# A change to a kernel

A Trainium2 kernel in raw Bass. Each change is traced through the code before it is run; then its result is given, and at the end why.

## The inputs

From the reference program:

~~~python
D_MODEL = 2048
BATCH = 1
SEQ = 256
DEPTH = 2
PLE_DIM = 256
POOL_EXPAND = 2
E_POOL = POOL_EXPAND * D_MODEL
POOL_WINDOWS = (2, 4, 8, 16)
N_POOL_GROUPS = len(POOL_WINDOWS)
G_POOL = E_POOL // N_POOL_GROUPS
N_HEADS = D_MODEL // 128
Q_RANK = 512
KV_RANK = 512
NOPE_DIM = 128
ROPE_DIM = 64
V_DIM = 128
QK_DIM = NOPE_DIM + ROPE_DIM
E_MLA = N_HEADS * V_DIM
ROPE_THETA = 10000.0
Q_BLOCK = 128
SM_SCALE = QK_DIM ** -0.5
NEG_INF = -1e30
EPS = 1e-6
N_POOL_LAYERS = (DEPTH + 1) // 2
N_MLA_LAYERS = DEPTH // 2
MLA_IN_DIM = Q_RANK + KV_RANK + ROPE_DIM + E_MLA
DEPTH_2 = 1
MEM_LEN = 256
HEAD_DIM = 64
A_WIDTH = 3 * D_MODEL // 8
A_HEADS = A_WIDTH // HEAD_DIM
A_PATTERNS = ((128, 1), (512, 4), (2048, 16))
B_WIDTH = D_MODEL // 4
B_HEADS = B_WIDTH // HEAD_DIM
BLOCK_Q = 128
C_HEADS = 4
C_VW = 3 * D_MODEL // 8
C_DV = C_VW // C_HEADS
C_DK = C_DV // 2
C_KW = C_HEADS * C_DK
C_GATE_RANK = 16
C_GATE_TAU = 16.0
C_CHUNK = 64
MIX_WIDTH = A_WIDTH + B_WIDTH + C_VW
def setup_inputs(seed=0):
    out = dict(first_inputs(seed))
    for name, value in second_inputs(seed + 1).items():
        if name != "x":
            out[name + "_2"] = value
    return out
def setup_inputs(seed=0):
    import zlib
    import numpy as np
    out = dict(_drawn_inputs(seed))
    spreads = {}
    factors = {'pool_scale': 2.949,
     'mla_q_norm': 4.87,
     'mla_kv_norm': 3.716,
     'ple_norm': 8.0,
     'mem_norm_2': 8.0,
     'f_bias_2': 64.0,
     'c_gate_b_2': 7.554,
     'c_norm_2': 5.779,
     'norm_cross_2': 8.0,
     'conv_b_2': 38.233,
     'norm_ffn_2': 8.0}
    for name, (base, spread) in spreads.items():
        noise = np.random.default_rng([zlib.crc32(name.encode()), seed]).standard_normal(out[name].shape)
        drawn = base * np.exp(spread * noise) if base else spread * noise
        out[name] = __import__('jax').numpy.asarray(drawn.astype(out[name].dtype))
    for name, factor in factors.items():
        out[name] = (out[name] * factor).astype(out[name].dtype)
    return out
~~~

## The kernel

This version passes the check below. Parts that the changes do not touch are left out, as marked.

~~~python
import math
from collections import namedtuple
from contextlib import ExitStack, contextmanager
import numpy as np
import concourse.bass as bass
from concourse import mybir
F32, F32R, I32 = mybir.dt.float32, mybir.dt.float32r, mybir.dt.int32
ACT = mybir.ActivationFunctionType
ALU = mybir.AluOpType
AXX = mybir.AxisListType.X
D = 2048
T = 256
# ... lines 13 to 17 left out
HEADS = 16
Q_RANK = KV_RANK = 512
NOPE, ROPE, VD = 128, 64, 128
A_W, B_W, C_KW, C_VW = 768, 512, 384, 768
A_H, B_H, C_H, C_DK, C_DV = 12, 8, 4, 96, 192
Z_W = 3 * A_W + 3 * B_W + B_H + 2 * C_KW + 2 * C_VW + 16
# ... lines 24 to 26 left out
Z_QC = Z_FL + B_H
# ... lines 28 to 35 left out
MIN_W = (Q_RANK + KV_RANK + ROPE + D) // 7
# ... lines 37 to 41 left out
LINEARS = [("pool", 160, 24), ("pool_out", 64, 4), ("proj0", 4, 4), ("gate0", 32, 4), ("mla_in", 56, 7), ("uq", 12, 6),
           ("ukv", 16, 8), ("mla_out", 32, 4), ("proj1", 4, 4), ("gate1", 32, 4), ("ckv", 16, 2), ("z", 104, 13),
# ... lines 44 to 54 left out
def shape_constants():
# ... lines 56 to 90 left out
    freq = (10000.0 ** (-np.arange(0, ROPE, 2, dtype=np.float32) / np.float32(ROPE))).astype(np.float32)
    return {"ident": ident, "flip": np.ascontiguousarray(ident[::-1]), "band": band.reshape(128, 4 * 384), "causal": causal, "rel": rel, "decay": decay,
            "masks": masks, "trio": trio, "freq": freq[None, :],
            "ones": np.ones((1, B_H * T), np.float32)}
Attention = namedtuple("Attention", "name heads d dv keys0")
class Tally:
    def __init__(self):
        self.n, self.reg, self.per = {}, None, {}
    def at(self, name, k=0):
        v = self.n.get(name, 0) + k
        return self.reg * self.per[name] + v if self.reg is not None and self.per.get(name) else v
# ... lines 102 to 104 left out
    def loop(self, reg, turns, **per):
        begin = dict(self.n)
        self.reg, self.per = reg, per
# ... lines 108 to 112 left out
        self.reg, self.per = None, {}
# ... lines 114 to 118 left out
def build(nc, a, out):
# ... lines 120 to 122 left out
    def S(name):
        if name not in sems:
            sems[name] = ctx.enter_context(nc.semaphore(name))
        return sems[name]
    base = (nc.sbuf_base + 63) // 64 * 64
    limit = nc.sbuf_usable_end
    def at(name, off, shape, dt=F32):
        size = int(np.prod(shape[1:])) * 4
        assert base + off + size <= limit, (name, base + off + size - limit)
        return nc.alloc_sbuf_tensor_at(name, shape, dt, offset=base + off)[:]
# ... lines 133 to 145 left out
    sums = fixed("square_sums", [128, 16, 2, 4])
    ms = fixed("mean_square", [128, 16, 2])
    rt = fixed("root", [128, 16, 2])
    rstd = fixed("rstd", [128, 16, 2])
    rc_cos = fixed("rope_cos", [128, 2, 32])
    rc_sin = fixed("rope_sin", [128, 2, 32])
    A0 = pos[0]
    def arena(name, off, shape, dt=F32):
        return at(name, A0 + off, shape, dt)
    xh = arena("x_hi", 0, [128, KT, T], F32R)
    xl = arena("x_lo", 16384, [128, KT, T], F32R)
    rows = arena("gain_rows", 32768, [128, 4, 128])
    hsq = arena("x_squares", 71680, [128, 2, D])
    y32 = arena("pool_y", 32768, [128, 32, T])
    band = arena("band", 65536, [128, 4, 384])
    ut = arena("u_tokens", 71680, [128, 2, 1024])
    sg = arena("silu_gate", 79872, [128, 2, 1024])
    plh = arena("pooled_hi", 88064, [128, 8, T], F32R)
    pll = arena("pooled_lo", 96256, [128, 8, T], F32R)
    mxs = arena("mixed_gated", 104448, [128, 2, 2, 512])
    yh = arena("pool_y_hi", 0, [128, 32, T], F32R)
    yl = arena("pool_y_lo", 32768, [128, 32, T], F32R)
    outt = arena("mixer_out", 65536, [128, 2, D])
    proj = arena("ple_proj", 81920, [128, 2, D])
    pgain = arena("post_gain", 98304, [128, D])
    sig = arena("ple_gate", 106496, [128, 2, 2, 512])
    ptok = arena("ple_tokens", 116736, [128, 2, 256])
    ph = arena("ple_hi", 118784, [128, 2, T], F32R)
# ... lines 174 to 180 stand in the diff
    qlh = arena("q_lat_hi", 83456, [128, 4, T], F32R)
    qll = arena("q_lat_lo", 87552, [128, 4, T], F32R)
    klh = arena("kv_lat_hi", 8192, [128, 4, T], F32R)
    kll = arena("kv_lat_lo", 12288, [128, 4, T], F32R)
    krope = [arena(f"k_rope{n}", 91648 + 256 * n, [128, 2, 32]) for n in range(4)]
    ra = arena("rope_a", 16384, [128, 2, HEADS, 32])
    rb = arena("rope_b", 20480, [128, 2, HEADS, 32])
    rc_ = arena("rope_c", 24576, [128, 2, HEADS, 32])
    rd = arena("rope_d", 28672, [128, 2, HEADS, 32])
    posi = arena("positions", 112640, [128, 2], I32)
    posf = arena("positions_f", 112672, [128, 2])
    freqs = arena("rope_freq", 112704, [128, 32])
    ang = arena("angle", 112896, [128, 2, 32])
    turns_ = arena("angle_turns", 113152, [128, 2, 32])
    red = arena("angle_reduced", 113408, [128, 2, 32])
    MLA_STAGE = [32768, 35328, 37888, 118784]
    SQ = {"mla": [arena(f"q_staged{j}", MLA_STAGE[j], [128, 2, 192]) for j in range(4)]}
# ... lines 198 to 204 stand in the diff
    psm = arena("prob_sum", 30752, [128, 4, 2])
    prc = arena("prob_scale", 30784, [128, 4, 2])
    KVM = 115456 - 512
    memt = arena("mem_tokens", 32768, [128, 2, D])
    kvm = arena("mem_kv", KVM, [128, 2, 1024])
    relb = arena("rel_bias", 32768, [128, A_H, T])
    Z0 = 32768 + A_H * T * 4
    z = arena("z", Z0, [128, 2, Z_W])
    MIX0 = Z0 + 2 * Z_W * 4
    mix = arena("mixed", MIX0, [128, 2, D])
    hyb_stage = [MIX0 + 4 * (A_W + B_W) + 1024 * j for j in range(3)] + [MIX0 + 4 * D + 4 * (A_W + B_W)]
    SQ["a"] = SQ["b"] = [arena(f"hybrid_q_staged{j}", hyb_stage[j], [128, 2, 64]) for j in range(4)]
    SK["a"] = SK["b"] = [arena(f"hybrid_k_staged{j}", hyb_stage[j] + 512, [128, 2, 64]) for j in range(4)]
    lgd = arena("log_decay", 110784, [128, 2, 392])
    la = arena("gate_abs", MIX0, [128, 2, 392])
    lm = arena("gate_min", MIX0 + 3136, [128, 2, 392])
    glt = arena("gl_T", MIX0 + 6272, [17, T])
    w2a = arena("gate_w2", MIX0 + 7296, [17, C_KW])
    trio = arena("running_sum", MIX0 + 8832, [128, 256])
    relone = arena("rel_onehot", MIX0 + 9856, [33, 384])
    relrow = arena("rel_rows", MIX0 + 11392, [A_H, 384])
    flip = arena("flip", MIX0 + 12928, [128, 128])
    reltab = arena("rel_table", MIX0 + 13440, [33, A_H])
# ... lines 228 to 235 stand in the diff
    assert 4096 + 9 * 512 <= 3 * A_W * 4 and 4096 + C_DV * 4 <= 3 * A_W * 4
    gq = arena("gla_q_T", 0, [96, C_H, T])
    gk = arena("gla_k_T", 4096, [96, C_H, T])
    ge = [arena(f"gla_decay{n}", o, [96, C_H, T]) for n, o in enumerate((8192, 26624))]
    gqs = [arena(f"gla_q_decayed{n}", o, [96, C_H, T]) for n, o in enumerate((12288, 32768))]
    gks = [arena(f"gla_k_decayed{n}", o, [96, C_H, T]) for n, o in enumerate((16384, 36864))]
    gat = arena("gla_attn", 20480, [128, 3, C_H, 128])
    oc = arena("gla_out", 40960, [128, 2, C_H, C_DV])
    osq = arena("gla_squares", 32768, [128, 2, C_H, C_DV])
    cst = arena("gla_stats", 47104, [128, 3, 8])
    cqt = arena("cross_q", 32768, [128, 2, 512])
    cot = arena("cross_out", 36864, [128, 2, 512])
    fy = arena("ffn_y", 32768, [128, FKT, T])
    fgs = arena("ffn_gate", 109568, [128, 2, 512])
    fvs = arena("ffn_val", 113664, [128, 2, 512])
    fcv = arena("ffn_conv", 117760, [128, 4, T])
    fyl = arena("ffn_y_lo", 32768, [128, FKT, T], F32R)
    fyh = arena("ffn_y_hi", 76800, [128, FKT, T], F32R)
    fgain = arena("final_gain", 0, [128, D])
    fout = arena("final_out", 8192, [128, 2, D])
    ps = ctx.enter_context(nc.psum_tensor("ps", [128, 8, 512], F32))[:]
    def MM(s, tt):
        return ps[:, 2 * s + tt, :]
    def TB(b):
        return ps[:, 4 + b, :]
    rel_scratch = nc.dram_tensor("rel_scratch", (A_H, 384), F32, kind="Internal").ap()
    def weights(ap):
        return ap.rearrange("(k p) n -> p k n", p=128)
# ... lines 264 to 278 left out
    def products(eng, linear, more=0):
        eng.wait_ge(S("w_used"), UNITS_END[linear] + RING + more)
# ... lines 281 to 295 left out
    AT = {"mla": 0, "a": 16, "b": 28, "cross": 36, "end": 40}
    def heads_done(eng, before):
        eng.wait_ge(S("at_done"), AT[before] + 4)
# ... lines 299 to 309 left out
    MLA = Attention("mla", HEADS, NOPE, VD, 128)
    DILATED = Attention("a", A_H, 64, 64, 128)
    FORGETTING = Attention("b", B_H, 64, 64, 128)
    CROSS = Attention("cross", 4, 128, 128, 256)
    def over_heads(eng, t, parts, step, behind=0, **per_turn):
        before = None
# ... lines 316 to 331 left out
    def _(sp):
        t = Tally()
        def unit(src, kts, width):
            slot = t.n.get("unit", 0) % RAW
            sp.wait_ge(S("w_lo"), t.at("unit", 1))
            if t.reg is not None:
                sp.sem_inc(S("units_begun"), 1)
            n = len(kts) * width
            dst = raw[:, slot, 0:n].rearrange("p (k n) -> p k n", n=width)
            sp.dma_start(dst, src).then_inc(S(f"raw_full{slot}"), 16)
            t.add("unit")
        def chunk(w, nkt, col, width=512):
            for kts in units_of(nkt, width):
                unit(w[:, kts[0]:kts[-1] + 1, bass.ds(col, width)], kts, width)
        def load(dst, src, sem):
            sp.dma_start(dst, src).then_inc(S(sem), 16)
# ... lines 348 to 352 left out
        with sp.Fori(0, WB) as g, t.loop(g, WB, unit=UNITS_POOL):
# ... lines 354 to 356 left out
            for c in range(2):
                for kts in units_of(8):
                    unit(w_group[:, bass.ds(g, 1), kts[0]:kts[-1] + 1, c * 512:(c + 1) * 512].rearrange("p g k n -> p (g k) n"),
# ... lines 360 to 391 left out
        def forget_rows(dst, heads, ones_row, sums, sem):
            n = heads.stop - heads.start
            load(dst[ones_row:ones_row + 1].rearrange("o h t -> o (h t)"), a["c_ones"][:, 0:n * T], sem)
            load(dst[1 - ones_row:2 - ones_row].rearrange("o h t -> o (h t)"), sums[heads, :], sem)
        sp.wait_ge(S("at_L"), AT["a"] + 8)
        forget_rows(cq2, slice(0, 8), 0, crow, "forget_q")
        sp.wait_ge(S("at_stage"), AT["b"])
        forget_rows(ck2[:, 4:8, :], slice(0, 4), 1, ncrow, "forget_k0")
        sp.wait_ge(S("at_L"), AT["b"])
        forget_rows(ck2[:, 0:4, :], slice(4, 8), 1, ncrow, "forget_k1")
# ... lines 402 to 414 left out
        for n in range(4):
            tt, cols = n // 2, slice(n % 2 * 1024, n % 2 * 1024 + 1024)
# ... lines 417 to 420 left out
    def _(pe):
# ... lines 422 to 448 left out
        def chunk(xhi, xlo, nkt, width=512, ready=None):
# ... lines 450 to 452 left out
            for kts in units:
                slot = t.n.get("unit", 0) % RING
                pe.wait_ge(S("w_lo"), t.at("unit", RAW + 1))
                for n, k in enumerate(kts):
# ... lines 457 to 460 left out
                    for tt in range(2):
                        tok = slice(tt * 128, tt * 128 + 128)
                        dst = MM(s, tt)[:, 0:width]
                        pe.matmul(dst, xhi[:, k, tok], wh, start=k == 0, stop=False)
                        pe.matmul(dst, xhi[:, k, tok], wl, start=False, stop=False)
                        last = pe.matmul(dst, xlo[:, k, tok], wh, start=False, stop=k == nkt - 1)
# ... lines 467 to 511 left out
        with pe.Fori(0, WB) as g, t.loop(g, WB, unit=UNITS_POOL, chunk=6, set0=3, set1=3, bank=8, bank0=2, bank1=2,
# ... lines 513 to 519 left out
            for k2 in range(4):
                b = take_bank()
                for k in range(2):
                    f = (2 * k2 + k) * 128
                    pe.matmul(TB(b)[:, k * 256:k * 256 + 256], ut[:, 0, f:f + 128],
                              band[:, bass.ds(g, 1), 0:256].rearrange("p o n -> p (o n)"), start=True, stop=False)
                    last = pe.matmul(TB(b)[:, k * 256 + 128:k * 256 + 256], ut[:, 1, f:f + 128],
                                     band[:, bass.ds(g, 1), 256:384].rearrange("p o n -> p (o n)"), start=False, stop=True)
# ... lines 528 to 551 left out
        pe.wait_ge(S("k_roped"), 1)
        b = take_bank()
        for tt in range(2):
            last = pe.transpose(TB(b)[0:64, tt * 128:tt * 128 + 128], kpe[:, tt, :], ident)
        last.then_inc(S("t_full"), 1)
        xpose(lat[:, :, 0:512], 4)
        ready_q = last_banks(2)
        for _ in range(2):
            chunk(xh, xl, KT, MIN_W)
        for c in range(6):
            chunk(qlh, qll, 4, ready=ready_q if c == 0 else None)
            if c == 0:
                xpose(lat[:, :, 512:1024], 4)
                ready_kv = last_banks(2)
        with pe.Fori(0, 2) as g, t.loop(g, 2, unit=8, chunk=4, set0=2, set1=2):
            for c in range(4):
                chunk(klh, kll, 4, ready=ready_kv if c == 0 else None)
        V = {"mla": lambda kb, hd: kv[:, kb, bass.ds(hd * 256 + 128, 128)],
             "a": lambda kb, hd: z[:, kb, bass.ds(hd * 64 + Z_VA, 64)],
             "b": lambda kb, hd: z[:, kb, bass.ds(hd * 64 + Z_VB, 64)],
             "cross": lambda kb, hd: kvm[:, kb, bass.ds(hd * 128 + 512, 128)]}
        def keep_warm(n):
            for _ in range(n):
                pe.matmul(ps[:, 3, 0:256], ident, causal, start=True, stop=True)
        def attention(parts, chunks):
            def scores(j, head):
                s, (at, hd) = slot(j, 1), head(1)
                if t.reg is None and t.n.get("at", 0) == AT[parts[0].name] and j == 1:
                    evacuated(pe, chunks)
# ... lines 581 to 598 stand in the diff
            def output(j, head):
                s, (at, hd) = slot(j, 3), head(3)
                pe.wait_ge(S("at_PTE"), t.at("at", 4 + j - 2))
                n = 0
                for q, nb in enumerate((at.keys0 // 128, 2)):
                    for kb in range(nb):
                        last = pe.matmul(ps[:, s, q * at.dv:q * at.dv + at.dv], PTS[s][:, n, :], V[at.name](kb, hd),
                                         start=kb == 0, stop=kb == nb - 1)
                        n += 1
                last.then_inc(S("at_O"), 1)
            def step(j, head):
                if head(3):
                    s, (at, hd) = slot(j, 3), head(3)
                    pe.wait_ge(S("at_P"), t.at("at", j - 2))
                    for n in range((at.keys0 + 256) // 128):
                        last = pe.transpose(TB(s)[:, n * 128:n * 128 + 128], LG_[s][:, n * 128:n * 128 + 128], ident)
                    last.then_inc(S("at_PT"), 1)
                if head(0):
                    s, (at, hd) = slot(j, 0), head(0)
                    B, A = TB(s), ps[:, s, :]
                    if at is CROSS:
                        q_st, k_st = cqt[:, :, hd * 128:hd * 128 + 128], kvm[:, :, hd * 128:hd * 128 + 128]
                    else:
                        q_st, k_st = SQ[at.name][s], SK[at.name][s]
                        pe.wait_ge(S("at_stage"), t.at("at", 1 + j))
                    pe.wait_ge(S("at_PTE"), t.at("at", 1 + j))
                    if at is MLA:
                        pe.wait_ge(S("at_done"), t.at("at", 1 + j))
                    pe.sem_inc(S("heads_begun"), 1)
                    for tt in range(2):
                        pe.transpose(B[0:at.d, tt * 128:tt * 128 + 128], q_st[:, tt, 0:at.d], ident)
                        if at is MLA:
                            pe.transpose(A[0:ROPE, tt * 128:tt * 128 + 128], q_st[:, tt, NOPE:NOPE + ROPE], ident)
                        last = pe.transpose(B[0:at.d, 256 + tt * 128:384 + tt * 128], k_st[:, tt, 0:at.d], ident)
                    last.then_inc(S("at_T"), 1)
                if head(3) and parts == [MLA]:
                    output(j, head)
                if head(1):
                    scores(j, head)
                if head(3) and parts != [MLA]:
                    output(j, head)
# ... lines 640 to 642 left out
        evacuated(pe, "ukv")
        attention([MLA], "ukv")
# ... lines 645 to 677 left out
        pe.matmul(TB(b)[0:B_H, 0:256], lf8[:, 0, :], trio, start=True, stop=False)
        pe.matmul(TB(b)[0:B_H, 128:256], lf8[:, 1, :], trio[:, 0:128], start=False, stop=True).then_inc(S("t_full"), 1)
# ... lines 680 to 683 left out
        attention([DILATED, FORGETTING], "z")
        for hd in range(C_H):
# ... lines 686 to 691 left out
        def decay_sums(lv):
# ... lines 693 to 695 left out
            for hd in range(C_H):
                for tt in range(2):
                    o = ps[0:C_DK, 2 * s + hd // 2, (hd % 2) * 256 + tt * 128:(hd % 2) * 256 + tt * 128 + 128]
# ... lines 699 to 703 left out
        for tt in range(2):
            b = take_bank()
            tok = slice(tt * 128, tt * 128 + 128)
            for hd in range(C_H):
                last = pe.matmul(TB(b)[:, hd * 128:hd * 128 + 128], gk[:, hd, tok], gq[:, hd, tok], start=True, stop=True)
            last.then_inc(S("t_full"), 1)
        for lv in range(8):
# ... lines 711 to 713 left out
            for tt in range(2 if lv else 1):
                b = take_bank()
                ktok = slice(tt * 128, tt * 128 + 128)
                qtok = ktok if lv else slice(128, 256)
# ... lines 718 to 722 left out
        for hd in range(C_H):
            v0, v1 = (z[:, tt, Z_VC + hd * C_DV:Z_VC + (hd + 1) * C_DV] for tt in range(2))
            pe.matmul(ps[:, hd, 0:C_DV], gat[:, 0, hd, :], v0, start=True, stop=True)
            pe.matmul(ps[:, hd, C_DV:2 * C_DV], gat[:, 2, hd, :], v0, start=True, stop=False)
            last = pe.matmul(ps[:, hd, C_DV:2 * C_DV], gat[:, 1, hd, :], v1, start=False, stop=True)
# ... lines 728 to 732 left out
        attention([CROSS], "cq")
# ... lines 734 to 767 left out
    def _(act):
        t = Tally()
        def hi(k):
            for _ in range(k):
                u = t.n.get("unit", 0)
                if t.reg is not None or u < TOTAL_UNITS:
                    slot = u % RAW
                    full = 16 * (u // RAW + 1)
                    act.wait_ge(S(f"raw_full{slot}"), t.reg * (t.per["unit"] * 16 // RAW) + full if t.reg is not None else full)
                    act.wait_ge(S("w_used"), t.at("unit", 1))
                    act.activation(w_hi[:, u % RING, :], raw[:, slot, :], ACT.Copy).then_inc(S("w_hi"), 1)
# ... lines 779 to 788 left out
        def xpose_hi(dst, nkt, g0=None):
            for g in range(nkt // 2):
                act.wait_ge(S("t_full"), t.at("bank", 1))
                bank = TB(t.n["bank"] % 4)
                if g0 is None:
                    last = act.activation(dst[:, 2 * g:2 * g + 2, :].rearrange("p k n -> p (k n)"), bank, ACT.Copy)
                else:
                    for k in range(2):
                        last = act.activation(dst[:, 2 * g + k, :], bank[:, k * 256:k * 256 + 256], ACT.Copy,
# ... lines 798 to 800 left out
        def square(src, dst, scale=1.0, width=512):
            if t.n.get("junk"):
                act.wait_ge(S("junk_written"), t.at("junk"))
            act.activation(junk[:, 0:width], src, ACT.Square, scale=scale, accum_out=dst).then_inc(S("junk_written"), 1)
            t.add("junk")
        def first_chunk(g0=None, src=None, slot=None, between=None):
            for g in range(KT // 2):
                xpose_hi(xh[:, 2 * g:2 * g + 2, :], 2, None if g0 is None else g0 + 2 * g)
# ... lines 809 to 811 left out
                if src is not None:
                    c, tt = g // 2, g % 2
                    square(src[:, tt, c * 512:(c + 1) * 512], sums[:, slot, tt, c:c + 1])
            if src is not None:
# ... lines 816 to 821 left out
            if src is not None:
# ... lines 823 to 827 left out
        def read_out(s, dst, func=ACT.Copy, scale=None, width=512):
            for tt in range(2):
                last = act.activation(dst(tt), MM(s, tt)[:, 0:width], func, scale=1.0 if scale is None else rstd[:, scale, tt:tt + 1])
            last.then_inc(S(f"mm_free{s}"), 1)
        def from_bank(dst, src, *more):
            b = t.n["bank"] % 4
            act.wait_ge(S("t_full"), t.at("bank", 1))
            last = act.activation(dst, TB(b)[src], ACT.Copy)
            if more:
                last = act.activation(more[0], TB(b)[src], ACT.Copy, scale=more[1])
            last.then_inc(S(f"t_free{b}"), 1)
            t.add("bank")
        def gain_columns(tiles):
            b = t.n.get("bank", 0) % 4
            act.wait_ge(S("t_full"), t.at("bank", 1))
            for n in tiles:
                r = sum(x for _, x in GAIN_TILES[n])
                last = act.activation(gain[:, n * 128:n * 128 + r], TB(b)[:, n * 128:n * 128 + r], ACT.Copy)
# ... lines 846 to 856 left out
        with act.Fori(0, WB) as g, t.loop(g, WB, unit=UNITS_POOL, chunk=6, bank=8):
# ... lines 858 to 865 left out
            for c in range(2):
                for k2 in range(2):
                    b = t.n["bank"] % 4
                    act.wait_ge(S("t_full"), t.at("bank", 1))
                    for k in range(2):
                        f = c * 4 + 2 * k2 + k
                        last = act.activation(y32[:, bass.ds(g * 8 + f, 1), :].rearrange("p o n -> p (o n)"),
                                              TB(b)[:, k * 256:k * 256 + 256], ACT.Copy,
                                              scale=gain[:, bass.ds(g * 8 + (GAIN["pool_scale"] + f), 1)])
# ... lines 875 to 877 left out
        products(act, "pool")
        for n in range(6):
            k = slice(Y_PIECES[n], Y_PIECES[n + 1])
            act.activation(yh[:, k, :], y32[:, k, :], ACT.Copy).then_inc(S("y_hi"), 1)
# ... lines 882 to 898 left out
            if c == 0:
                act.wait_ge(S("rope_reduced"), 2)
                act.activation(rc_sin, ang, ACT.Sin)
                act.activation(rc_cos, red, ACT.Sin).then_inc(S("rope_tables"), 1)
        layer_end(0, 1)
        s = first_chunk(GAIN["pre1"], h, 3)
        def latent(s, tt, c0, c1, col, slot, part):
            square(MM(s, tt)[:, c0:c1], sums[:, slot, tt, part:part + 1], rstd[:, 3, tt:tt + 1], c1 - c0)
            return act.activation(lat[:, tt, col:col + c1 - c0], MM(s, tt)[:, c0:c1], ACT.Copy, scale=rstd[:, 3, tt:tt + 1])
        for tt in range(2):
            last = latent(s, tt, 0, MIN_W, 0, 4, 0)
        last.then_inc(S(f"mm_free{s}"), 1)
        s = chunk(8)
        more = Q_RANK - MIN_W
        for tt in range(2):
            latent(s, tt, 0, more, MIN_W, 4, 1)
            last = latent(s, tt, more, MIN_W, Q_RANK, 5, 0)
        last.then_inc(S(f"mm_free{s}"), 1)
        s = chunk(8)
        more = Q_RANK + KV_RANK - 2 * MIN_W
        for tt in range(2):
            latent(s, tt, 0, more, 2 * MIN_W, 5, 1)
            act.activation(kpe[:, tt, :], MM(s, tt)[:, more:more + ROPE], ACT.Copy, scale=rstd[:, 3, tt:tt + 1])
            last = act.activation(gm[:, tt, 0:MIN_W - more - ROPE], MM(s, tt)[:, more + ROPE:MIN_W], ACT.Silu, scale=rstd[:, 3, tt:tt + 1])
        last.then_inc(S(f"mm_free{s}"), 1)
        for c in range(4):
            if c == 1:
                root(4)
# ... lines 927 to 933 stand in the diff
        act.wait_ge(S("rstd4"), 1)
        act.wait_ge(S("rstd5"), 1)
        for c in range(6):
            read_out(chunk(2), lambda tt: qt[:, tt, c * 512:(c + 1) * 512], scale=4)
            if c == 0:
                xpose_hi(klh, 4, GAIN["kv_norm"])
        with act.Fori(0, 2) as g, t.loop(g, 2, unit=8, chunk=4):
            for c in range(4):
                read_out(chunk(2), lambda tt: kv[:, tt, bass.ds(g * 2048 + c * 512, 512)], scale=5)
        def attention(parts):
            def step(j, head):
                if head(3):
                    s, (at, hd) = slot(j, 3), head(3)
                    act.wait_ge(S("at_PT"), t.at("at", j - 2))
                    act.activation(PTS[s].rearrange("p k n -> p (k n)")[:, 0:at.keys0 + 256], TB(s)[:, 0:at.keys0 + 256], ACT.Copy)\
                       .then_inc(S("at_PTE"), 1)
                if head(0):
# ... lines 951 to 957 stand in the diff
                    act.wait_ge(S("at_L"), t.at("at", j - 1))
                    for q, (c0, n) in enumerate(((0, at.keys0), (at.keys0, 256))):
                        last = act.activation(LG_[s][:, c0:c0 + n], LG_[s][:, c0:c0 + n], ACT.Exp, bias=nmx[:, s, q:q + 1],
                                              accum_out=psm[:, s, q:q + 1])
                    last.then_inc(S("at_P"), 1)
            over_heads(act, t, parts, step, behind=3)
        attention([MLA])
        heads_done(act, "a")
        xpose_hi(ph, 2)
        for c in range(NCH):
            mixer_chunk(chunk(8) if c else first_chunk(), 6, c)
        layer_end(1, 6)
        for c in range(2):
            read_out(chunk(8) if c else first_chunk(GAIN["mem"], memt, 8), lambda tt: kvm[:, tt, c * 512:(c + 1) * 512], scale=8)
        from_bank(relrow, (slice(0, A_H), slice(0, 384)))
        banks_read(act, t)
        act.dma_start(rel_scratch, relrow).then_inc(S("rel_out"), 16)
        def z_out(s, col, width):
            read_out(s, lambda tt: z[:, tt, bass.ds(col, width)], scale=9, width=width)
        z_out(first_chunk(GAIN["mix"], h, 9), *Z_FIRST[0])
        z_out(chunk(8), *Z_FIRST[1])
        for n in range(A_H // 2):
            from_bank(relb[:, 2 * n:2 * n + 2, :].rearrange("p h n -> p (h n)"), (slice(0, 128), slice(0, 512)))
            if n % 2:
                hi(1)
        z_out(chunk(5), *Z_FIRST[2])
        act.wait_ge(S("ones_set"), 2)
        from_bank(glt[0:16, :], (slice(0, 16), slice(0, 256)))
# ... lines 986 to 993 left out
        from_bank(crow, (slice(0, B_H), slice(0, 256)), ncrow, -1.0)
# ... lines 995 to 1000 left out
        attention([DILATED, FORGETTING])
        heads_done(act, "cross")
        for hd in range(C_H):
            act.wait_ge(S("t_full"), t.at("bank", 1))
            b = t.n["bank"] % 4
            act.activation(gq[:, hd, :], TB(b)[0:C_DK, 0:256], ACT.Copy, scale=C_DK ** -0.5)
            act.activation(gk[:, hd, :], TB(b)[0:C_DK, 256:512], ACT.Copy).then_inc(S(f"t_free{b}"), 1)
            t.add("bank")
        for lv in range(8):
# ... lines 1010 to 1013 left out
            act.activation(ge[s], ps[0:C_DK, 2 * s:2 * s + 2, :].rearrange("p b (h n) -> p (b h) n", h=2), ACT.Exp, scale=1.0 / 16.0)\
# ... lines 1015 to 1031 left out
        products(act, "out2")
        read_out(first_chunk(GAIN["cross"], h, 10), lambda tt: cqt[:, tt, :], scale=10)
        attention([CROSS])
# ... lines 1035 to 1038 left out
        products(act, "co")
# ... lines 1040 to 1056 left out
        def y_hi(n):
            k = slice(8 * n, min(8 * n + 8, FKT))
            act.wait_ge(S("y_pairs"), 2 * n + 2 if n < 4 else 11)
            act.activation(fyh[:, k, :], fy[:, k, :], ACT.Copy).then_inc(S("fy_hi"), 1)
# ... lines 1061 to 1082 left out
    def _(dve):
# ... lines 1084 to 1094 left out
        def lo(k):
            for _ in range(k):
                u = t.n.get("unit", 0)
                if t.reg is not None or u < TOTAL_UNITS:
# ... lines 1099 to 1111 left out
        def xpose_lo(dst, hi_part, nkt, g0=None):
            for g in range(nkt // 2):
                dve.wait_ge(S("x_hi"), t.at("xh", 1))
                b = t.n["bank"] % 4
                if g0 is None:
                    k = slice(2 * g, 2 * g + 2)
                    last = dve.tensor_tensor(dst[:, k, :].rearrange("p k n -> p (k n)"), TB(b),
                                             hi_part[:, k, :].rearrange("p k n -> p (k n)").bitcast(F32), ALU.subtract)
                else:
                    for k in range(2):
                        c = g0 + 2 * g + k
                        last = dve.scalar_tensor_tensor(dst[:, 2 * g + k, :], TB(b)[:, k * 256:k * 256 + 256], gain[:, c:c + 1],
# ... lines 1124 to 1127 left out
        def first_chunk(g0=None, slot=None, between=None):
            for g in range(KT // 2):
                k = slice(2 * g, 2 * g + 2)
                xpose_lo(xl[:, k, :], xh[:, k, :], 2, None if g0 is None else g0 + 2 * g)
# ... lines 1132 to 1134 left out
            if slot is not None:
# ... lines 1136 to 1182 left out
        with dve.Fori(0, WB) as g, t.loop(g, WB, unit=UNITS_POOL, chunk=6, bank=8, xh=4):
# ... lines 1184 to 1187 left out
            for c in range(2):
                s = chunk(4)
                if c == 0:
                    for k in range(2):
                        dve.wait_ge(S(f"mm_free{k}"), t.reg * 3 + (t.n["chunk"] - 1) // 2 + 1)
# ... lines 1193 to 1196 left out
        for n in range(6):
            k = slice(Y_PIECES[n], Y_PIECES[n + 1])
# ... lines 1199 to 1206 left out
        def layer_end(n, slot, mixer):
# ... lines 1208 to 1210 left out
            def update(c):
                cols = slice(c * 512, c * 512 + 512)
# ... lines 1213 to 1292 left out
        def attention(parts):
            def logits(j, head):
                s, (at, hd) = slot(j, 1), head(1)
                dve.wait_ge(S("at_S"), t.at("at", j))
                scale = (NOPE + ROPE if at is MLA else at.d) ** -0.5
                for q, (c0, nk) in enumerate(((0, at.keys0), (at.keys0, 256))):
                    src, dst = ps[:, s, c0:c0 + nk], LG_[s][:, c0:c0 + nk]
                    if at is CROSS:
                        last = dve.tensor_scalar(dst, src, scale, None, ALU.mult)
                    else:
                        mask = relb[:, bass.ds(hd, 1), :].rearrange("p o n -> p (o n)") if at is DILATED else causal
                        last = dve.scalar_tensor_tensor(dst, src, scale, mask[:, 256 - nk:256], ALU.mult, ALU.add)
                link(last)
                for q, (c0, nk) in enumerate(((0, at.keys0), (at.keys0, 256))):
                    last = dve.reduce_max(nmx[:, s, q:q + 1], LG_[s][:, c0:c0 + nk], AXX, negate=True)
                last.then_inc(S("at_L"), 1)
            def output(j, head):
                s, (at, hd) = slot(j, 3), head(3)
                dve.wait_ge(S("at_O"), t.at("at", j - 2))
                link(dve.reciprocal(prc[:, s, :], psm[:, s, :]))
                for q in range(2):
                    src, scale = ps[:, s, q * at.dv:q * at.dv + at.dv], prc[:, s, q:q + 1]
                    if at is MLA:
                        gate = gm[:, q, bass.ds(hd * VD, VD)]
                        last = dve.scalar_tensor_tensor(gate, src, scale, gate, ALU.mult, ALU.mult)
                    else:
                        dst, col = {"a": (mix, 0), "b": (mix, A_W), "cross": (cot, 0)}[at.name]
                        last = dve.tensor_scalar(dst[:, q, bass.ds(hd * at.dv + col, at.dv)], src, scale, None, ALU.mult)
                last.then_inc(S("at_done"), 1)
            def step(j, head):
                if head(3) and parts == [MLA]:
                    output(j, head)
                if head(1):
                    logits(j, head)
                if head(3) and parts != [MLA]:
# ... lines 1328 to 1333 stand in the diff
        for c in range(1, NCH):
            skip(8)
        layer_end(1, 6, "mla_out")
        first_chunk(GAIN["mem"], 8, last_gated)
        skip(8)
        t.add("bank")
        first_chunk(GAIN["mix"], 9)
        skip(8)
        t.add("bank", A_H // 2)
        skip(8)
        t.add("bank")
        skip(8)
        gate_columns_out(dve)
        link(dve.tensor_tensor(la[:, :, C_KW:C_KW + B_H], z[:, :, Z_FL:Z_FL + B_H], fbias.unsqueeze(1).broadcast_to([128, 2, B_H]), ALU.add))
        for tt in range(2):
            dve.wait_ge(S("t_full"), t.at("bank", 1))
            b = t.n["bank"] % 4
            dve.tensor_copy(la[:, tt, 0:C_KW], TB(b)[:, 0:C_KW]).then_inc(S(f"t_free{b}"), 1)
            t.add("bank")
        banks_read(dve, t)
        link(dve.tensor_scalar(lm, la, 0.0, None, ALU.min))
        dve.scalar_tensor_tensor(la, la, 0.0, lm, ALU.max, ALU.subtract).then_inc(S("gate_abs"), 1)
        lo(3)
        dve.wait_ge(S("gate_exp"), 2)
        link(dve.tensor_tensor(lgd, lm, la, ALU.subtract))
        dve.tensor_scalar(lf8, lgd[:, :, C_KW:C_KW + B_H], 8.0, None, ALU.mult).then_inc(S("log_forget"), 1)
        skip(5)
        t.add("bank")
        skip(8)
        columns(2)
        for _ in Z_LAST:
            skip(8)
# ... lines 1366 to 1371 stand in the diff
        def attn_part(tt, lv, first=False):
            dve.wait_ge(S("t_full"), t.at("bank", 1))
            b = t.n["bank"] % 4
            src = TB(b).rearrange("p (h n) -> p h n", h=C_H)
            if first:
                ins = dve.tensor_tensor(gat[:, tt], src, gmask[:, 0, :].unsqueeze(1).broadcast_to([128, C_H, 128]), ALU.mult)
            elif lv == 0:
                ins = dve.tensor_copy(gat[:, 2], src)
            else:
                ins = dve.copy_predicated(gat[:, tt], gmask[:, lv, :].bitcast(I32).unsqueeze(1).broadcast_to([128, C_H, 128]), src)
            ins.then_inc(S(f"t_free{b}"), 1)
            t.add("bank")
        for tt in range(2):
            attn_part(tt, 0, True)
        banks_read(dve, t)
        def decayed(lv):
            dve.wait_ge(S("gla_e"), lv + 1)
            dve.tensor_tensor(gqs[lv % 2], gq, ge[lv % 2], ALU.mult)
            dve.tensor_tensor(gks[lv % 2], gk, ge[lv % 2], ALU.mult).then_inc(S("gla_s"), 1)
        decayed(0)
        for lv in range(8):
            if lv < 7:
                decayed(lv + 1)
            banks_read(dve, t)
            for tt in range(2 if lv else 1):
                attn_part(tt, lv)
        dve.wait_ge(S("gla_o"), 1)
        for tt in range(2):
            last = dve.tensor_copy(oc[:, tt], ps[:, 0:4, tt * C_DV:(tt + 1) * C_DV])
# ... lines 1401 to 1419 left out
        def add_chunk(s, col):
            for tt in range(2):
                hc = h[:, tt, bass.ds(col, 512)]
# ... lines 1423 to 1430 left out
        attention([CROSS])
# ... lines 1432 to 1435 left out
        def up_turn(width, tile, then, units=8):
# ... lines 1437 to 1444 left out
            col = lambda name, k: gain[:, bass.ds(tile + (GAIN[name] + k), 1)]
# ... lines 1446 to 1450 left out
            for k in range(nt):
                last = dve.scalar_tensor_tensor(fcv[:, k, 1:T], bank(k)[:, 0:T - 1], col("conv_w1", k), fcv[:, k, 1:T], ALU.mult, ALU.add)
            link(last)
            lo(min(then, 1))
            for k in range(nt):
                last = dve.scalar_tensor_tensor(fcv[:, k, 2:T], bank(k)[:, 0:T - 2], col("conv_w0", k), fcv[:, k, 2:T], ALU.mult, ALU.add)
# ... lines 1457 to 1467 left out
            for k2 in range(2):
                n = min(2, nt - 2 * k2)
                b = t.n["bank"] % 4
                ins = dve.tensor_tensor(fy[:, bass.ds(tile + 2 * k2, n), :], fcv[:, 2 * k2:2 * k2 + n, :],
# ... lines 1472 to 1479 left out
        def y_lo(n):
            k = slice(8 * n, min(8 * n + 8, FKT))
            dve.wait_ge(S("fy_hi"), n + 1)
            dve.tensor_tensor(fyl[:, k, :], fy[:, k, :], fyh[:, k, :].bitcast(F32), ALU.subtract).then_inc(S("fy_lo"), 1)
        for n in range(2):
            y_lo(n)
            lo(2)
        up_turn(512, 36, 8, units=4)
        for n in range(2, 4):
            y_lo(n)
            lo(2)
        lo(4)
        up_turn(384, 40, 3, units=0)
        for n in range(4, 6):
            y_lo(n)
        for c in range(NCH):
            add_chunk(chunk(len(units_of(FKT)) - (0 if c else 3)), c * 512)
        norm(12)
        dve.wait_ge(S("final_gained"), NCH)
        for tt in range(2):
            for c in range(2):
                cols = slice(c * 1024, c * 1024 + 1024)
                dve.tensor_scalar(fout[:, tt, cols], fout[:, tt, cols], rstd[:, 12, tt:tt + 1], None, ALU.mult).then_inc(S("final"), 1)
    @block.gpsimd
    def _(pool):
        t = Tally()
        Q = {"mla": lambda hd: qt[:, :, bass.ds(hd * 192, 192)], "a": lambda hd: z[:, :, bass.ds(hd * 64 + Z_QA, 64)],
             "b": lambda hd: z[:, :, bass.ds(hd * 64 + Z_QB, 64)]}
        K = {"mla": lambda hd: kv[:, :, bass.ds(hd * 256, 128)], "a": lambda hd: z[:, :, bass.ds(hd * 64 + Z_KA, 64)],
# ... lines 1509 to 1515 stand in the diff
                    first(j)
                if head(4) or t.n.get("at"):
                    pool.wait_ge(S("at_T"), t.at("at", j - 3))
# ... lines 1519 to 1528 stand in the diff
        def load(dst, src, sem):
            pool.dma_start(dst, src).then_inc(S(sem), 16)
        def layer_end(n):
            products(pool, "pool" if n == 0 else "ukv", 8)
            load(pgain, a["post_norm"][n:n + 1, :].broadcast_to([128, D]), f"post_gain_in{n}")
            pool.wait_ge(S(f"post_gain_in{n}"), 16)
            for c in range(NCH):
                chunk_out(pool, ("pool_out", "mla_out")[n], c)
                cols = slice(c * 512, c * 512 + 512)
                for tt in range(2):
                    last = pool.tensor_tensor(outt[:, tt, cols], outt[:, tt, cols], pgain[:, cols], ALU.mult)
                last.then_inc(S("post_gained"), 1)
        load(posi, a["positions"].rearrange("o (t p) -> p (o t)", p=128), "pos_in")
        load(freqs, a["c_freq"].broadcast_to([128, 32]), "pos_in")
        load_gains(pool, (1, 2, 3), "rows_in1")
        load(causal, a["c_causal"], "causal_in")
        load(ptok, tokens(a["p"][0, 0]), "ple_in0")
        pool.wait_ge(S("h_in"), 32)
        for c in range(NCH):
            cols = slice(c * 512, c * 512 + 512)
            for tt in range(2):
                last = pool.tensor_tensor(hsq[:, tt, cols], h[:, tt, cols], h[:, tt, cols], ALU.mult)
            last.then_inc(S("x_squared"), 1)
        layer_end(0)
        products(pool, "proj0")
        load(ptok, tokens(a["p"][1, 0]), "ple_in1")
        def first_mla(j):
            if j == 0:
                pool.wait_ge(S("q_roped"), 2)
            chunk_out(pool, "ukv", j // 2, of=8)
        stage(MLA, first_mla)
# ... lines 1560 to 1570 left out
        load(fbias, a["f_bias_2"].broadcast_to([128, B_H]), "hyb_in")
        load(trio, a["c_trio"], "hyb_in")
        pool.wait_ge(S("rel_out"), 16)
        for hd in range(A_H):
            load(relb[:, hd, :], bass.AP(tensor=rel_scratch.tensor, offset=hd * 384, ap=[[1, 128], [1, 256]]), "rel_in")
        stage(DILATED, lambda j: chunk_out(pool, "z", 5, of=13))
        stage(FORGETTING)
# ... lines 1578 to 1587 left out
        products(pool, "up")
        load(fgain, a["norm_final_2"].unsqueeze(0).broadcast_to([128, D]), "final_gain_in")
        pool.wait_ge(S("final_gain_in"), 16)
        for c in range(NCH):
            chunk_out(pool, "down", c)
            cols = slice(c * 512, c * 512 + 512)
# ... lines 1594 to 1602 left out
def kernel(**inputs):
# ... lines 1604 to 1611 left out
    out = nc.dram_tensor("out_0", (1, T, D), F32, kind="ExternalOutput").ap()
# ... lines 1613 to 1615 left out
~~~

## The check

Each version is built for the chip and then run in the instruction-level simulator with its race detector on. The run must end, and the outputs must be finite and agree with the reference within bounds. A version can fail by a data race, a semaphore race, a deadlock, NaN or inf, wrong values, a read of memory that it has not written, or a refusal by the build. The simulator fills memory that was never written with NaN and refuses most reads of bytes that still belong to an earlier tile.

## Change 1, to the kernel above

~~~diff
--- before.py
+++ after.py
@@ -174,7 +174,7 @@
     pl = arena("ple_lo", 120832, [128, 2, T], F32R)
     lat = arena("latents", 32768, [128, 2, 1024])
     kpe = arena("k_pe", 40960, [128, 2, 64])
-    kpt = arena("k_pe_T", 41472, [64, T])
+    kpt = arena("k_pe_T", 41472, [128, T])
     gm = arena("mla_gate", 42496, [128, 2, D])
     qt = arena("mla_q", 58880, [128, 2, HEADS * 192])
     kv = arena("mla_kv", 83456, [128, 2, HEADS * 256])
@@ -198,7 +198,7 @@
     SK = {"mla": [arena(f"k_staged{j}", MLA_STAGE[j] + 1536, [128, 2, 128]) for j in range(4)]}
     QK = [arena(f"qk_T{j}", 7680 * j + 2560, [128, 2, T]) for j in range(4)]
     PTS = [arena(f"p_T{j}", 7680 * j + 2560, [128, 4, 128]) for j in range(4)]
-    QP = [arena(f"q_pe_T{j}", 7680 * j + 4608, [64, T]) for j in range(4)]
+    QP = [arena(f"q_pe_T{j}", 7680 * j + 4608, [128, T]) for j in range(4)]
     LG_ = [arena(f"logits{j}", 7680 * j + 5632, [128, 512]) for j in range(4)]
     assert 7680 * 4 <= 32768
     nmx = arena("neg_max", 30720, [128, 4, 2])
@@ -228,8 +228,8 @@
     fbias = arena("f_bias", MIX0 + 13504, [128, B_H])
     lf8 = arena("log_forget", MIX0 + 13536, [128, 2, B_H])
     crow, ncrow = junk[0:B_H, 0:256], junk[0:B_H, 256:512]
-    cq2 = arena("forget_q", 32768, [2, B_H, T])
-    ck2 = arena("forget_k", 40960, [2, B_H, T])
+    cq2 = arena("forget_q", 32768, [66, B_H, T])[64:66]
+    ck2 = arena("forget_k", 40960, [66, B_H, T])[64:66]
     dmat = arena("gla_sums", Z0 + 4096, [128, 9, 128])
     gmask = arena("gla_masks", Z0 + 4 * Z_W, [128, 8, 128])
     cnb = arena("c_norm", Z0 + 4 * Z_W + 4096, [128, C_DV])
@@ -581,18 +581,15 @@
                 pe.wait_ge(S("at_done"), t.at("at", j))
                 if at is FORGETTING:
                     pe.wait_ge(S("rows_staged"), t.at("at", j) - AT["b"])
-                    pe.wait_ge(S("forget_k0" if t.reg is None else "forget_k1"), 32)
+                if t.reg is None and j == 1 and at is not FORGETTING:
+                    if at is not CROSS:
+                        pe.wait_ge(S(f"{at.name}_padded"), 1)
                 pe.wait_ge(S("at_TE"), t.at("at", j))
                 for q, (c0, nk) in enumerate(((0, at.keys0), (at.keys0, 256))):
                     dst, tok = ps[:, s, c0:c0 + nk], slice(q * 128, q * 128 + 128)
-                    if at is FORGETTING:
-                        row = hd + 4 if isinstance(hd, int) and hd < 4 else hd - 4
-                        pe.matmul(dst, QP[s][0:2, tok], ck2[:, bass.ds(row, 1), 0:nk].rearrange("p o n -> p (o n)"),
-                                  start=True, stop=False)
                     if at is MLA:
-                        pe.matmul(dst, QP[s][0:ROPE, tok], kpt[:, 0:nk], start=True, stop=False)
-                    last = pe.matmul(dst, QK[s][0:at.d, 0, tok], QK[s][0:at.d, 1, 0:nk],
-                                     start=at is not FORGETTING and at is not MLA, stop=True)
+                        pe.matmul(dst, QP[s][:, tok], kpt[:, 0:nk], start=True, stop=False)
+                    last = pe.matmul(dst, QK[s][:, 0, tok], QK[s][:, 1, 0:nk], start=at is not MLA, stop=True)
                 last.then_inc(S("at_S"), 1)
                 if t.reg is None and t.n.get("at", 0) == AT[parts[0].name] and j < 3:
                     keep_warm(6)
@@ -927,7 +924,7 @@
                 root(5)
             if c == 2:
                 hi(2)
-                from_bank(kpt, (slice(0, 64), slice(0, 256)))
+                from_bank(kpt[0:64], (slice(0, 64), slice(0, 256)))
                 xpose_hi(qlh, 4, GAIN["q_norm"])
             col = c * MIN_W + MIN_W - more - ROPE
             read_out(chunk(6 if c == 2 else 8), lambda tt: gm[:, tt, col:col + MIN_W], ACT.Silu, scale=3, width=MIN_W)
@@ -951,7 +948,7 @@
                     s, (at, hd) = slot(j, 0), head(0)
                     act.wait_ge(S("at_T"), t.at("at", 1 + j))
                     if at is MLA:
-                        act.activation(QP[s], ps[0:ROPE, s, 0:256], ACT.Copy)
+                        act.activation(QP[s][0:ROPE], ps[0:ROPE, s, 0:256], ACT.Copy)
                     act.activation(QK[s][0:at.d], TB(s)[0:at.d, :].rearrange("p (m n) -> p m n", m=2), ACT.Copy).then_inc(S("at_TE"), 1)
                 if head(2):
                     s, (at, hd) = slot(j, 2), head(2)
@@ -1328,6 +1325,11 @@
                     output(j, head)
             over_heads(dve, t, parts, step, behind=3, chain=8)
         dve.wait_ge(S("causal_in"), 16)
+        products(dve, "ukv")
+        dve.memset(kpt[64:128], 0.0)
+        for n in range(4):
+            last = dve.memset(QP[n][64:128], 0.0)
+        last.then_inc(S("mla_padded"), 1)
         attention([MLA])
         xpose_lo(pl, ph, 2)
         first_chunk()
@@ -1366,6 +1368,9 @@
         evacuated(dve, "z")
         products(dve, "z")
         banks_read(dve, t)
+        for n in range(4):
+            last = dve.memset(QK[n][64:128].rearrange("p m n -> p (m n)"), 0.0)
+        last.then_inc(S("a_padded"), 1)
         attention([DILATED, FORGETTING])
         t.add("bank", C_H)
         dve.wait_ge(S("gla_in"), 48)
@@ -1509,7 +1514,9 @@
              "b": lambda hd: z[:, :, bass.ds(hd * 64 + Z_KB, 64)]}
         def stage(part, first=None):
             def rows_of(s, hd):
-                pool.tensor_copy(QP[s][0:2, :], cq2[:, bass.ds(hd, 1), :].rearrange("p o n -> p (o n)")).then_inc(S("rows_staged"), 1)
+                row = hd + 4 if isinstance(hd, int) and hd < 4 else hd - 4
+                pool.tensor_copy(QK[s][64:66, 0, :], cq2[:, bass.ds(hd, 1), :].rearrange("p o n -> p (o n)"))
+                pool.tensor_copy(QK[s][64:66, 1, :], ck2[:, bass.ds(row, 1), :].rearrange("p o n -> p (o n)")).then_inc(S("rows_staged"), 1)
             def step(j, head):
                 s, (at, hd) = slot(j, 0), head(0)
                 if first and not head(4):
@@ -1519,10 +1526,14 @@
                 pool.tensor_copy(SQ[at.name][s], Q[at.name](hd))
                 pool.tensor_copy(SK[at.name][s], K[at.name](hd)).then_inc(S("at_stage"), 1)
                 if at is FORGETTING and head(4):
+                    if t.reg is not None and j == 0:
+                        pool.wait_ge(S("forget_k1"), 32)
                     pool.wait_ge(S("at_S"), t.at("at", j - 3))
                     rows_of(s, hd)
                 elif at is FORGETTING and j == 3:
                     pool.wait_ge(S("forget_q"), 32)
+                    pool.wait_ge(S("forget_k0"), 32)
+                    pool.wait_ge(S("at_S"), AT["b"])
                     for n in range(4):
                         rows_of(n, n)
             over_heads(pool, t, [part], step)
~~~

### Trace

1. The diff, hunk by hunk.
- `kpt` grows from 64 to 128 partitions, bytes 41472 to 42496 of the arena.
- `QP[j]` grows to 128 partitions, 1024 bytes at 7680j+4608.
- `cq2` and `ck2` move from partitions 0-1 to 64-65, same offsets.
- PE `scores`: the forgetting matmul and its `forget_k0`/`forget_k1` wait go. A wait on `mla_padded` or `a_padded` comes in at j == 1. The `QK` matmul contracts over 128 partitions for every part.
- ACT: `kpt[0:64]` and `QP[s][0:ROPE]` name the old halves.
- DVE before MLA: `products(dve, "ukv")`, memsets of `kpt[64:128]` and `QP[n][64:128]`, `mla_padded`.
- DVE before the hybrid attention: memset of `QK[n][64:128]`, `a_padded`.
- Pool `rows_of`: writes `QK[s][64:66]` from `cq2` and `ck2`. New waits on `forget_k1`, `forget_k0` and `at_S` >= 28.

2. Shapes. `kpt` ends at 41472 + 1024 = 42496, where `gm` begins. `QP[j]` ends at 7680j + 5632, where `LG_[j]` begins. No free bytes are added.

3. MLA padding. Could the memsets hit live data in partitions 64-127? `QP[0]` lies in `xh`. `QP[1]` is 12288-13312, inside `kll`. `QP[2]` at 19968-20992 crosses `ra`/`rb`, and `QP[3]` at 27648-28672 lies in `rc_`. PE's reads of `xh` and `kll` end with the ukv products, for which `products(dve, "ukv")` waits on `w_used`. The rope code is left out; no printed ACT or pool line computes it. `kpt` at 41472 lies past `kpe`, which ends at 41472, and inside `yl`, whose products ended a layer earlier.

4. Could that DVE wait block the loader? PE runs `evacuated(pe, "ukv")` before any MLA head, and DVE's first attention wait was already `at_S`. All low parts of ukv were therefore due from DVE before this point, and the added wait asks for nothing later. PE waits for `mla_padded` before the first score. `QP` is shared with no probability tile, so its zero half survives all 16 heads. MLA closes.

5. `cq2`/`ck2` move. `forget_rows` indexes `dst[ones_row:ones_row + 1]` on the sliced view, so rows 64 and 65 are filled. The offsets over `relb` and `z` are unchanged, and both of those span 128 partitions, so the existing `at_L` >= 24, `at_stage` >= 28 and `at_L` >= 28 waits protect the same columns. Heads 0-3 go to rows 4-7 and `row = hd + 4` reads them; heads 4-7 use `hd - 4`. Pool waits for both loads in the printed lines, with `forget_k1` at the loop's first turn. Source and destination start at partition 64, inside the same 16-partition core share; the ordinary pool copy has no objection there.

6. Hybrid padding. DVE's memset waits `products(dve, "z")`, so `xh`/`xl` are finished with. PE waits `a_padded` 1 before head 16's scores. Do the zeros in `QK[n][64:128]` survive?
`QK[j]` is `arena(..., 7680 * j + 2560, [128, 2, T])`, and `PTS[j]` is `arena(..., 7680 * j + 2560, [128, 4, 128])`. Both are 2048 bytes at one address. ACT writes `PTS[s]` on all 128 partitions, columns 0 to `at.keys0 + 256` = 384.
Head 16 uses slot 0: scores, then `PTS[0]` takes probabilities. Head 20 uses slot 0 again. ACT rewrites only `QK[0][0:64]`, so partitions 64-127 hold head 16's probabilities in columns 0-383 and zeros in 384-511.
The contraction now adds a sum of products of old probabilities to the scores for keys 0-127. That is finite and wrong. Its size depends on how peaked the softmax is, which the code does not fix.

7. Is step 6 also a race? For head index j, PE waits `at_PTE` at 1+j. The output wait `4 + j - 2` for head j-3 shows that this semaphore starts at 4, so 1+j covers head j-4's copy. ACT's `PTS[0]` write for head 16 is ordered before head 20's score reads. In the dilated part this is stale content, not a race.

8. Forgetting rows. Pool writes `QK[s][64:66]`, which are now bytes of `PTS[s]`. What orders the pool against ACT's `PTS[s]` write and PE's `output` read for the slot's previous head?
At FORGETTING's j == 3, pool stages head 31 (after `at_T` >= 28), waits `forget_q`, `forget_k0` and `at_S` >= AT["b"] = 28, then runs `rows_of(n, n)` for n = 0..3.
`at_S` = 28 means head 27 has been scored. In PE's order, head 27 is scored at step 28. Its probabilities are transposed at step 30, after ACT's exponential, and then ACT writes `PTS[3]`. PE reads `PTS[3]` in `output`, also at step 30, after `at_PTE`.
`at_S` thus guards the old `QP` reuse but not the `PTS` life of the same bytes.

9. Does another chain order them? PE's forgetting scores wait `rows_staged`. Head 28 at step 29 needs 1, so the step 30 transposes come after `rows_of(0, 0)` only. Head 29's scores, needing 2, follow the step 30 transposes. `rows_of(3, 3)` is the fourth increment, and PE first needs it at step 32. So pool's write to `QK[3][64:66]` and ACT's write of `PTS[3]` for head 27 have no order either way. The `forget_q` and `forget_k0` waits reach back to `at_L` >= 24 and `at_stage` >= 28, neither of them a completion of `PTS[3]`. There is no wait by pool on `at_PTE`, `at_O` or `at_done` in the printed step.

10. The steady turn repeats it. For head 32 in slot 0, pool waits `at_S` for head 28 only and then writes `QK[0][64:66]`, while head 28's `PTS[0]` is written at step 31 and read by `output`. If pool is early, ACT overwrites the two rows; if pool lands between ACT and PE, the probabilities in those two rows are replaced. The Trainium skill's overview states that engines have their own instruction streams and synchronize only through semaphores, so nothing implicit orders pool with ACT.

11. Other places. Could the new waits hang? Pool's `at_S` >= 28 needs only dilated scores, which wait on no forgetting rows, and `forget_k1` needs `at_L` >= 28. Both are reachable before PE needs the rows concerned. CROSS has d = 128, so the full contraction adds nothing there. `QK` columns 384-511 were zeroed, so no unwritten read arises.

12. Ranking. Two faults come from `QK` and `PTS` sharing bytes. The stale padding from head 20 on yields finite wrong scores, visible only in the final comparison. The unordered pool writes against ACT's `PTS` write and PE's `PTS` read appear during the run, on every schedule as an absence of order. With the race detector on, the forecast is a data race on `QK[s][64:66]`/`PTS[s]` at the start of the forgetting heads; wrong values are the alternative.

Verdict before the run: it fails with a data race (chance of passing: 3 in 100).

### Result

The version read memory that it had not written, or went out of bounds.

~~~text
RuntimeError: Attempt to read data for sbuf tensor qk_T0_115 (id: 72) accessed memory that's potentially conflicting with
  - p_T0_119 (line 132, 
~~~

## Trying a fix

Step 6 found it: `qk_T0`, slot 0's `QK`, is read while upper partitions belong to `p_T0`, its `PTS`; 115, 72 and 119 only identify tensors, and the message is cut after line 132. The widened read needs separate bytes, which also removes step 8's race.

~~~diff
--- before.py
+++ after.py
@@ -198,5 +198,5 @@
     SK = {"mla": [arena(f"k_staged{j}", MLA_STAGE[j] + 1536, [128, 2, 128]) for j in range(4)]}
     QK = [arena(f"qk_T{j}", 7680 * j + 2560, [128, 2, T]) for j in range(4)]
-    PTS = [arena(f"p_T{j}", 7680 * j + 2560, [128, 4, 128]) for j in range(4)]
+    PTS = [arena(f"p_T{j}", 7680 * j, [128, 4, 128]) for j in range(4)]
     QP = [arena(f"q_pe_T{j}", 7680 * j + 4608, [128, T]) for j in range(4)]
     LG_ = [arena(f"logits{j}", 7680 * j + 5632, [128, 512]) for j in range(4)]
~~~

`PTS[j]` takes 2048 of the 2560 bytes before `QK[j]`, unused by the printed attention tiles, so the zero rows survive and `at_S` guards pool's rows. Older tiles there (`xh`, `klh`, `kll`, the rope buffers) are last read before the first probability copy. The arena total is unchanged. The main remaining risk is a fault that the stop hid in the forgetting heads; the `QP` memsets over rope bytes, whose left-out code likely runs on DVE, ran before it. Chance of passing: 80 in 100.

The patched version failed with a data race.

~~~text
RaceCondition: Serialization hazard (Pool instruction with Q7 core 4 reading SBUF partitions 64-79 then Pool instruction with Q7 core 0 reading SBUF partitions 64-79): the earlier instruction is Pool instruction #129 and engine Pool is only synchronized with Pool instructions through #123 when the current instruction issues; two Q7 cores both reading, or both writing, the same 16 SBUF partitions at the same time can corrupt data and hang the Pool engine (seen on trn2 hardware). Make the Pool engine wait for the earlier instruction's completion before it issues the current one.
Earlier instruction:
I-17960 :  PL TensorCopy out=[dt.float32@hybrid_k_staged3_146_set:[[128, 128], [1, 128]]] in=[dt.float32@z_137_set+3008:[[12336, 128], [6168, 2], [1, 64]]]  update:S[at_stage]++1
Current instruction:
[cut]
~~~

### A second try, on top of the first

The first fault is gone: the `qk_T0` refusal no longer shows, and one it hid appears. Instruction #129 writes `hybrid_k_staged3` from `z`, head 31's key staging, over 128 partitions: core 4 handles 64-79. The current instruction is cut; by the code it is likely the first `rows_of(0, 0)` copy, whose operands start at partition 64, so core 0 handles 64-79. Pool is synchronized only through #123. The move of `cq2` and `ck2` to `[64:66]` set this off; trace step 5 wrongly found no objection. The reverse order has the same slip: the next head's staging copies follow the row copies. Pool must wait for `at_stage` before each row group and for `rows_staged` after it, in both branches. Consecutive row copies share core 0.

~~~diff
--- before.py
+++ after.py
@@ -1530,11 +1530,15 @@
                         pool.wait_ge(S("forget_k1"), 32)
                     pool.wait_ge(S("at_S"), t.at("at", j - 3))
+                    pool.wait_ge(S("at_stage"), t.at("at", 1 + j))
                     rows_of(s, hd)
+                    pool.wait_ge(S("rows_staged"), t.at("at", 1 + j) - AT["b"])
                 elif at is FORGETTING and j == 3:
                     pool.wait_ge(S("forget_q"), 32)
                     pool.wait_ge(S("forget_k0"), 32)
                     pool.wait_ge(S("at_S"), AT["b"])
+                    pool.wait_ge(S("at_stage"), t.at("at", 1 + j))
                     for n in range(4):
                         rows_of(n, n)
+                    pool.wait_ge(S("rows_staged"), t.at("at", 1 + j) - AT["b"])
             over_heads(pool, t, [part], step)
         def load(dst, src, sem):
~~~

At the peeled j == 3 the counts are `at_stage` 32 and `rows_staged` 4; head 32 in the loop needs 33 and 5. Each wait counts increments that Pool itself issued earlier, so none can deadlock, and both orders of core 0 against core 4 are closed. The risk is a count that the left-out part of `over_heads` shifts, or another fault behind this one; PE already uses the same count forms, which favours a pass. Chance of passing: 82 in 100.

The patched version passed the check.

The pass confirms both tries together: separate `PTS` bytes and the Pool waits leave neither the refusal nor the core hazard (the patched version was not run on a chip). It is a cure, and the 128-partition contraction stays. Pool gives up the overlap of its row copies with neighbouring staging copies. No run tested the `rows_staged` waits alone. The first try's "likely runs on DVE" guessed at left-out rope code. Its list of older tiles left out `xl`, which the moved `PTS[2]` and `PTS[3]` also cross.

## Why change 1 failed

The rule that decides the refusal is the checker's: most reads of bytes that still belong to an earlier tile are refused, this matmul's among them. Before the change the score matmul read `QK[s][0:at.d]`, exactly the rows that ACT had just refilled under that name. A chip would be harmed too: by the code, the contraction would add products of old probabilities to the scores (not run).

The second fault has another rule. In a Pool compute instruction the Q7 cores are counted from the operand's start partition, and nothing but a completed wait or an explicit drain keeps two cores from both reading, or both writing, the same 16 partitions at the same time. Before the change the row copies started at partition 0, like the staging copies, so the same core served those partitions in both.

The trace in hindsight. Step 6 found the cause but its "That is finite and wrong." names only what a chip would compute, not what the check would report. It treated the aliased bytes as ordinary stale data, without applying the stated rule that the simulator refuses most reads of bytes still belonging to an earlier tile. Step 11 repeated the error with "no unwritten read arises", looking only at columns 384 to 511 and not at whose name last wrote columns 0 to 383.

Step 12 then called the stale padding "visible only in the final comparison", which the refusal disproves, and ranked a later event first. The race of steps 8 to 10 needs the forgetting heads, whose rows go in after head 27 is scored. Head 20's read comes earlier and fails on every schedule. Comparing the `QK` and `PTS` definitions with `QK[s][0:at.d]` on ACT's side would have shown the refusal, and 20 before 27 its rank.

The race itself, pool writing `QK[s][64:66]` against `PTS[s]`, follows from the printed waits but was not reached in the first run. The patched version lacks it, because the two tiles no longer share bytes.

Step 5 missed the second fault. It compared the source and destination of one copy, both at partition 64, but not that copy with the staging copies next to it, which start at partition 0.

To carry over. When a matmul is widened over padding zeroed once, check every tile that shares those bytes for a write between the memset and each later read. Where one exists, expect this simulator to refuse the first such read before any wrong value or later race is reported. When a Pool operand moves to another start partition, check which core then serves its partitions in every Pool instruction that no completed wait or explicit drain separates from it.
